# A change to a kernel

A Trainium2 kernel in raw Bass. Each change is traced through the code before it is run; then its result is given, and at the end why.

## The inputs

From the reference program:

~~~python
D_MODEL = 1024
BATCH = 1
SEQ = 512
DEPTH = 2
GRID_W = 64
CTX_LEN = 256
HEAD_DIM = 64
N_GROUPS = 4
MIX_WIDTH = D_MODEL
GROUP_WIDTH = MIX_WIDTH // N_GROUPS
GROUP_HEADS = GROUP_WIDTH // HEAD_DIM
Q_BLOCK = 128
ROPE_THETA = 10000.0
NORM_EPS = 1e-6
NEG_INF = -1e30
GQA_KV_HEADS = 2
MLA_Q_RANK = D_MODEL // 4
MLA_KV_RANK = D_MODEL // 8
MLA_NOPE_DIM = 64
MLA_ROPE_DIM = 32
MLA_V_DIM = GROUP_WIDTH // GROUP_HEADS
RWKV_DECAY_LORA = 64
RWKV_ICLR_LORA = 64
RWKV_GATE_LORA = 160
RWKV_GN_EPS = 64e-5
SWA_KV_HEADS = 2
WINDOW = 128
D_FF = 4 * D_MODEL
A_COLS = GROUP_WIDTH + 2 * GQA_KV_HEADS * HEAD_DIM
B_COLS = MLA_Q_RANK + MLA_KV_RANK + MLA_ROPE_DIM
C_COLS = 3 * GROUP_WIDTH + RWKV_DECAY_LORA + RWKV_ICLR_LORA + RWKV_GATE_LORA
D_COLS = GROUP_WIDTH + 2 * SWA_KV_HEADS * HEAD_DIM
IN_COLS = A_COLS + B_COLS + C_COLS + D_COLS
IN_CUTS = (A_COLS, A_COLS + B_COLS, A_COLS + B_COLS + C_COLS)
kernel_name = 'hybrid_parallel_group_flow_block'
~~~

The reference program's inputs, by name, type and shape:

~~~text
x: float32 [1, 512, 1024]
c: float32 [1, 1024]
ctx: float32 [1, 256, 1024]
c_ctx: float32 [1024]
w_mod: float32 [2, 1024, 6144]
b_mod: float32 [2, 6144]
g_pre_mix: float32 [2, 1024]
g_post_mix: float32 [2, 1024]
g_pre_mlp: float32 [2, 1024]
g_post_mlp: float32 [2, 1024]
w_in: float32 [2, 1024, 2496]
gqa_q_norm: float32 [2, 64]
gqa_k_norm: float32 [2, 64]
mla_q_norm: float32 [2, 256]
mla_kv_norm: float32 [2, 128]
mla_w_uq: float32 [2, 256, 384]
mla_w_ukv: float32 [2, 128, 512]
rwkv_mu: float32 [2, 1056]
rwkv_w0: float32 [2, 2, 256]
rwkv_w2: float32 [2, 2, 64, 256]
rwkv_a0: float32 [2, 2, 256]
rwkv_a2: float32 [2, 2, 64, 256]
rwkv_k_k: float32 [2, 2, 256]
rwkv_k_a: float32 [2, 2, 256]
rwkv_r_k: float32 [2, 4, 64]
rwkv_g2: float32 [2, 160, 256]
rwkv_ln_w: float32 [2, 256]
rwkv_ln_b: float32 [2, 256]
swa_sink: float32 [2, 4]
w_out: float32 [2, 1024, 1024]
w_mlp1: float32 [2, 1024, 4096]
w_mlp2: float32 [2, 4096, 1024]
~~~

## The kernel

This version passes the check below. Parts that the changes do not touch are left out, as marked.

~~~python
from contextlib import ExitStack
import concourse.bass as bass
from concourse import mybir
import numpy as np
ALU = mybir.AluOpType
ACT = mybir.ActivationFunctionType
AX = mybir.AxisListType
F32 = mybir.dt.float32
BF16 = mybir.dt.bfloat16
F32R = mybir.dt.float32r
ds = bass.ds
P = 128
DM = 1024
KT = DM // P
LAT = 512
CTX = 256
TOK = LAT + CTX
NBL, NBC = LAT // P, CTX // P
NB = NBL + NBC
DEPTH = 2
NZ = 20
NMOD = 48
SLOTS = 4
SLAB = 1024
# ... lines 25 to 44 left out
NEG = -1e30
A_Q, A_K, A_V, D_Q, D_K, D_V, C_Q, C_KV = 0, 2, 3, 4, 6, 7, 8, 10
R_R, R_K, R_V, R_WA, R_GL, R_MISC = 11, 13, 15, 17, 18, 19
LAST = DEPTH - 1
# ... lines 49 to 65 left out
W_QB, W_KB, W_VB, W_VA, W_VD = 0, 3072, 6144, 7680, 8448
W_ROPE, W_WMASK, W_UQ, W_UKV = 9472, 11520, 13056, 13824
W_P, W_PT, W_QT = 14336, 15872, 17408
# ... lines 69 to 72 left out
RM, NS_ = TN, ABR
WORK = 18432
F_SLAB = NZ * TOK
F_WORK = F_SLAB + SLOTS * SLAB
FLAT = F_WORK + WORK
W_HI, W_LO, W_SPLIT = 0, KT * TOK, 14336
def backbone(nc, xT_d, cT_d, pcol_d, constf_d, constm_d, rope_d, wmask_d, wmod_d, win_d, wout_d, w1_d, w2_d,
             uq_d, ukv_d, w2a2_d, g2_d, ln_d, smask_d, out_d):
    with ExitStack() as ctx:
# ... lines 82 to 88 left out
        hT = sb("hT", KT * TOK)
        flat = sb("flat", FLAT)
        zT, slab, work = flat[:, 0:F_SLAB], flat[:, F_SLAB:F_WORK], flat[:, F_WORK:FLAT]
# ... lines 92 to 100 left out
        omm = sb("omm", 32)
        small = sb("small", 96)
# ... lines 103 to 105 left out
        ps = ctx.enter_context(nc.psum_tensor("ps", [P, 4096], F32))
        xv = xT[:, :].rearrange("p (k t) -> p k t", k=KT)
        hv = hT[:, :].rearrange("p (k t) -> p k t", k=KT)
        zv = zT[:, :].rearrange("p (k t) -> p k t", k=NZ)
# ... lines 110 to 112 left out
        ident, ones, bd = (kf[:, k * P:(k + 1) * P] for k in (K_ID, K_ONES, K_BD))
# ... lines 114 to 121 left out
        scan_rows, tail_rows = work[:, W_SCAN:W_SCAN + 1536], work[:, 0:1024]
        def wv(at, *dims):
            n = int(np.prod(dims))
            if len(dims) == 1:
                return work[:, at:at + n]
            if len(dims) == 2:
                return work[:, at:at + n].rearrange("p (a b) -> p a b", a=dims[0])
            return work[:, at:at + n].rearrange("p (a b c) -> p a b c", a=dims[0], b=dims[1])
        qB, kB = wv(W_QB, 4, TOK), wv(W_KB, 4, TOK)
        vB, vA = wv(W_VB, NB, 256), wv(W_VA, NB, P)
        vD = wv(W_VD, 8, P)
# ... lines 133 to 139 stand in the diff
        qb = wv(W_QT, 4, P)
        kwin = zT[:, C_KV * TOK:C_KV * TOK + 384]
        mix = hT[:, 4 * TOK:6 * TOK].rearrange("p (b f) -> p b f", b=NB)
        O_AT, SPREAD_AT = 3072, 3584
        ROWS_OF = (0, 2, 1, 3, 0, 1, 2, 3, 0, 2, 1, 3)
        TILE_OF = (0, 1, 2, 3, 6, 7)
        def parts(name, over, at, cols):
            return nc.alloc_sbuf_tensor_at(name, [P, cols], F32R, offset=place[over] + 4 * at)
        wparts = parts("wparts", "work", W_SPLIT, 4 * SLAB)
# ... lines 149 to 181 left out
        HALF = [F_WORK + W_SCAN + x * SCAN_HALF for x in range(2)]
# ... lines 183 to 234 left out
        s_qa = sem("s_qa")
        s_qb = sem("s_qb")
        s_qd = sem("s_qd")
        s_kw = sem("s_kw")
        s_vw = sem("s_vw")
        s_sum = sem("s_sum")
        s_spr = sem("s_spr")
        s_spre = sem("s_spre")
        s_S = sem("s_S")
        s_nm = sem("s_nm")
        s_P = sem("s_P")
        s_es = sem("s_es")
        s_T = sem("s_T")
        s_pta = sem("s_pta")
        s_ptd = sem("s_ptd")
        s_O = sem("s_O")
        s_on = sem("s_on")
# ... lines 252 to 267 left out
        def pair(name):
# ... lines 269 to 276 left out
        s_av, s_ave = pair("s_av"), pair("s_ave")
        s_X, s_Xm, s_Tp = pair("s_X"), pair("s_Xm"), pair("s_Tp")
        s_Z, s_Za, s_Zd = pair("s_Z"), pair("s_Za"), pair("s_Zd")
        s_RM, s_R, s_N, s_Ne = pair("s_RM"), pair("s_R"), pair("s_N"), pair("s_Ne")
        s_c, s_st = sem("s_c"), sem("s_st")
        s_y, s_ye = pair("s_y"), pair("s_ye")
        s_whi = sem("s_whi")
        s_seen = sem("s_seen")
        s_sawslab = sem("s_sawslab")
        s_rout = sem("s_rout")
        s_ot = sem("s_ot")
# ... lines 288 to 299 stand in the diff
            return n == 0 or n % 2 == 1
        def streams(l):
            return ((NBL, 0), (NBC, NBL)) if l < DEPTH - 1 else ((NBL, 0),)
        SQ = 4 * KT
        STEPS = 3
        B_CTX, B_IN, B_OUT = slice(4, 6), slice(1, 3), slice(0, 4, 3)
# ... lines 306 to 308 left out
        def answered(l, s):
            return visit(l, s) - (1 if l == LAST and s > 0 else 0)
# ... lines 311 to 316 left out
        class Chain:
            def __init__(self, eng, s):
                self.eng, self.s, self.n, self.i, self.per, self.mark = eng, s, 0, None, 0, 0
            def link(self, ins):
                ins.then_inc(self.s, 1)
                self.n += 1
                if self.i is None:
                    self.eng.wait_ge(self.s, self.n)
                else:
                    self.eng.wait_ge(self.s, self.i * self.per + self.n)
            def enter(self, i, per):
                self.i, self.per, self.mark = i, per, self.n
            def leave(self, trips):
                assert self.n - self.mark == self.per, (self.n - self.mark, self.per)
                self.n = self.mark + trips * self.per
                self.i = None
# ... lines 333 to 339 left out
        def _(sp):
# ... lines 341 to 353 left out
            for l in range(DEPTH):
# ... lines 355 to 361 left out
                for dst, src in ((rope, rope_d), (wmask, wmask_d), (uq, uq_d[l]), (ukv, ukv_d[l])):
                    sp.dma_start(dst, src).then_inc(s_atab, 16)
# ... lines 364 to 394 left out
        def _(pool):
# ... lines 396 to 398 left out
            def split(q, fill, tile, hi_done=None):
                src = slab[:, q * SLAB:(q + 1) * SLAB]
# ... lines 401 to 407 left out
                pool.tensor_tensor(wlo[q % 2], src, whi[q % 2], ALU.subtract).then_inc(s_used[q], 1)
            def splits(n, per, fill, tile, hi=None):
                with pool.Fori(0, n) as i:
                    ch.enter(i, per * SLOTS if hi is None else 2)
                    for j in range(per):
                        for q in range(SLOTS):
                            k = j * SLOTS + q
                            done = None if hi is None or k < 2 else i * (2 * KT - 2) + (hi + k - 1)
# ... lines 416 to 425 left out
            for l in range(DEPTH):
# ... lines 427 to 429 left out
                pool.memset(vD[:, 0, :], 0.0)
                pool.memset(vD[:, 5, :], 0.0).then_inc(s_pads, 1)
                pool.wait_ge(s_pair, 12 * l + 2)
                pool.memset(zv[:, D_V, 0:P], 0.0)
                pool.memset(zv[:, D_V, P + LAT:TOK], 0.0).then_inc(s_pads, 1)
                pool.wait_ge(s_pair, 12 * (l + 1))
                pool.wait_ge(s_roped, 11 * (l + 1))
                pool.wait_ge(s_pads, 2 * (l + 1))
# ... lines 438 to 444 stand in the diff
                    for k in range(9)[i * 3:i * 3 + 3]:
                        z = zv[:, R_R + k, :]
                        ch.link(pool.tensor_tensor(nbs[:, 1:TOK - 1], z[:, 0:TOK - 2], z[:, 2:TOK], ALU.add))
                        pool.tensor_copy(nbs[:, 0:1], z[:, 1:2])
                        pool.tensor_copy(nbs[:, TOK - 1:TOK], z[:, TOK - 2:TOK - 1])
                        pool.tensor_copy(nbs[:, LAT - 1:LAT], z[:, LAT - 2:LAT - 1])
                        ch.link(pool.tensor_copy(nbs[:, LAT:LAT + 1], z[:, LAT + 1:LAT + 2]))
                        pool.tensor_tensor(z, z, omm[:, k:k + 1].to_broadcast([P, TOK]), ALU.mult)
                        ch.link(pool.tensor_tensor(nbs, nbs, omm[:, 9 + k:10 + k].to_broadcast([P, TOK]), ALU.mult))
                        ch.link(pool.tensor_tensor(z, z, nbs, ALU.add))
                pool.sem_inc(s_shift, 1)
                pool.wait_ge(s_on, mixed(l))
                for i, (dst, src) in enumerate(((w2a2, w2a2_d[l]), (g2a, g2_d[l, :, 0:256]), (g2b, g2_d[l, 0:32, 256:512]),
                                                (smask, smask_d))):
                    pool.dma_start(dst, src).then_inc(s_rtab, 16)
# ... lines 460 to 509 left out
        def _(act):
            nc_ = nc.scalar
            def par(l, name, k=0):
                return pcol[:, l * NPC + PC[name] + k:l * NPC + PC[name] + k + 1]
# ... lines 514 to 516 left out
            def squares(l, which, src, first=0, last=KT):
                t = TOK if which == 0 or l < DEPTH - 1 else LAT
                for k in range(first, last):
# ... lines 520 to 527 left out
                    nc_.activation(sq[:, k, 0:t], src[:, k, 0:t], ACT.Square).then_inc(s_sq, 1)
            def root(n, nb):
                act.wait_ge(s_ssq, n + 1)
                nc_.activation(rcol[:, 0:nb], ps[:, NS:NS + nb] if narrow(n) else rcol[:, 0:nb], ACT.Sqrt,
                               scale=1.0 / DM,
                               bias=eps[:, 0:1]).then_inc(s_rt, 1)
            def first_parts(l, which):
                for k in range(KT):
                    act.wait_ge(s_xn, 16 * l + 4 * which + k + 1)
                    for s, a, b in segs(l, which == 2):
                        ins = nc_.activation(pre_hi[which][:, k, a:b], hv[:, k, a:b], ACT.Identity,
                                             bias=mods[:, l, 12 * which + k, s:s + 1])
                    ins.then_inc(s_h, 1)
            for l in range(DEPTH):
                def mod_rows(done, n, bank_at, row, col):
                    act.wait_ge(done, n)
                    nc_.activation(row[:, col * 512:(col + 1) * 512], ps[:, bank_at * 512:(bank_at + 1) * 512],
                                   ACT.Copy).then_inc(s_modrow, 1)
# ... lines 546 to 564 left out
                for n, tile in enumerate(ORDER):
# ... lines 566 to 569 left out
                    nc_.activation(zv[:, tile, 0:t], ps[:, (q % 2) * 1024:(q % 2) * 1024 + t], ACT.Copy).then_inc(s_ev, 1)
                    if tile in NORMED:
                        act.wait_ge(s_ev, 1 + 60 * l + n + 1)
                        nc_.activation(zv[:, 13 + NORMED.index(tile), :], zv[:, tile, :], ACT.Square).then_inc(s_psq, 1)
                    if n == LOOPED:
                        for width, a, b in ((64, 0, 36), (256, 36, 42), (128, 42, 48)):
                            ins = nc_.activation(small[:, a:b], ps[:, AS + a:AS + b], ACT.Sqrt, scale=1.0 / width,
                                                 bias=eps[:, 0:1])
                        ins.then_inc(s_prt, 1)
                for n in range(12):
                    if n == 2:
                        act.wait_ge(s_roped, 11 * l + 6)
                        nc_.activation(kB[64:96], zv[64:96, R_MISC, :].unsqueeze(1).to_broadcast([32, 4, TOK]),
                                       ACT.Copy).then_inc(s_krc, 1)
# ... lines 584 to 597 left out
                    else:
                        ins = nc_.activation(wv(W_VB + 1024, 512), ps[:, o:o + 512], ACT.Copy)
                    ins.then_inc(s_paire, 1)
                mod_rows(s_used[SLOTS - 1], F_REST[l] + 3, 7, modrow, 1)
                act.wait_ge(s_roped, 11 * (l + 1))
                def queries(group, off):
                    if group == 1:
                        nc_.activation(qb[0:96], qB[0:96, :, ds(off, P)], ACT.Copy, scale=96.0 ** -0.5).then_inc(s_qb, 1)
                    else:
                        q, tile, done = ((qa, A_Q, s_qa), None, (qd, D_Q, s_qd))[group]
# ... lines 608 to 653 stand in the diff
                nc_.activation(zv[:, R_GL, :], zv[:, R_GL, :], ACT.Sigmoid)
                nc_.activation(zv[0:32, R_MISC, :], zv[0:32, R_MISC, :], ACT.Sigmoid).then_inc(s_gate, 1)
                for n in range(4):
                    nc_.activation(rn[:, n, :], zv[:, R_K + n % 2, :], ACT.Square, scale=par(l, "k_k", n)).then_inc(s_kkq, 1)
                mod_rows(s_used[SLOTS - 1], F_REST[l] + 4, 4, scan_rows, 0)
                for n in range(12):
                    if n == 7:
                        mod_rows(s_used[SLOTS - 1], F_REST[l] + 5, 4, scan_rows, 1)
                    if n == 2:
                        act.wait_ge(s_kks, l + 1)
                        nc_.activation(small[:, 0:48], ps[:, KS:KS + 48], ACT.Sqrt).then_inc(s_kkr, 1)
# ... lines 665 to 669 left out
                    elif n < 6:
# ... lines 671 to 673 left out
                        nc_.activation(kd[:, n - 2, :], aa[:, n - 2, :], ACT.Identity, scale=par(l, "k_a", n - 2),
                                       bias=omm[:, 16 + n:17 + n]).then_inc(s_aa, 1)
# ... lines 676 to 684 left out
                for n in range(4):
                    act.wait_ge(s_cs, 4 * l + n + 1)
                    src = sg[:, n, :] if n >= 2 else cs[:, n, :]
# ... lines 688 to 690 left out
                    nc_.activation(ei[:, n, :], src, ACT.Exp, scale=DECAY).then_inc(s_ex, 1)
                    act.wait_ge(s_dec, 4 * l + n + 1)
                    nc_.activation(cs[:, n, :], src, ACT.Exp, scale=-DECAY).then_inc(s_ex, 1)
                mod_rows(s_used[SLOTS - 1], F_REST[l] + 7, 4, scan_rows, 0)
                def masked_keys(s, x):
                    act.wait_ge(s_ak[x], visit(l, s) + 1)
                    nc_.activation(cells(-1, HALF[x] + AKR, [1, 1024]), ps[:, 2048 * x + 1024:2048 * x + 2048],
                                   ACT.Copy).then_inc(s_ake[x], 1)
# ... lines 699 to 713 left out
                def out_part(f, t):
                    if f in (4, 5):
                        act.wait_ge(s_ot, 2 * l + 2)
                        src = ps[:, 2048 + (f % 2) * 1024:2048 + (f % 2) * 1024 + t]
                    else:
                        src = hv[:, f, 0:t]
                    nc_.activation(o_hi[:, f, 0:t], src, ACT.Copy).then_inc(s_ote, 1)
                nbk = NB if l < DEPTH - 1 else NBL
                t = nbk * P
                for s in range(STEPS):
# ... lines 724 to 727 left out
                    for x in range(2):
                        act.wait_ge(s_kt[x], n + 1)
                        nc_.activation(cells(-1, HALF[x] + TOKS, [1, 1024]), ps[:, 2048 * x + 1024:2048 * x + 2048],
                                       ACT.Copy).then_inc(s_ke[x], 1)
                    for x in range(2):
                        act.wait_ge(s_an[x], n + 1)
                        nc_.activation(cells(-1, HALF[x] + AN, [1, 512]), ps[:, 2048 * x + 512:2048 * x + 1024],
                                       ACT.Copy).then_inc(s_ane[x], 1)
# ... lines 736 to 740 left out
                    for x in range(2):
                        act.wait_ge(s_av[x], n + 1)
                        nc_.activation(cells(-1, HALF[x] + AV, [1, 512]), ps[:, 2048 * x + 1536:2048 * x + 2048],
                                       ACT.Copy).then_inc(s_ave[x], 1)
# ... lines 745 to 747 left out
                    if s == 0:
                        act.wait_ge(s_bonps, l + 1)
                        nc_.activation(bon[:, :], ps[:, BONUS:BONUS + NB * 4], ACT.Copy).then_inc(s_bon, 1)
                    for x in range(2):
                        act.wait_ge(s_Z[x], n + 1)
                        nc_.activation(cells(-1, HALF[x] + ZZ, [1, 512]), ps[:, 2048 * x:2048 * x + 512],
                                       ACT.Copy).then_inc(s_Za[x], 1)
                    for x in range(2):
                        act.wait_ge(s_N[x], n + 1)
                        nc_.activation(cells(-1, HALF[x] + NS_, [1, 512]), bank(-1, 2048 * x, [512, 2], [1, 256]),
                                       ACT.Copy).then_inc(s_Ne[x], 1)
# ... lines 759 to 772 left out
                with act.Fori(0, KT // SLOTS) as i:
                    for q in range(SLOTS):
                        act.wait_ge(s_tile[q], 1 + i + (TILES * l + T_OUT + 1))
                        src = ps[:, (q % 2) * 1024:(q % 2) * 1024 + t]
                        nc_.activation(zT[:, ds(i * (SLOTS * TOK) + (KT + q) * TOK, t)], src, ACT.Square).then_inc(s_sq, 1)
                        nc_.activation(zT[:, ds(i * (SLOTS * TOK) + q * TOK, t)], src, ACT.Copy).then_inc(s_ev, 1)
# ... lines 779 to 799 left out
        def _(dve):
# ... lines 801 to 810 left out
            V.tensor_reduce(pick[:, :], ident.rearrange("p (q m) -> p m q", q=4)[:, 0:2, :], AX.X, ALU.add).then_inc(s_silu, 1)
# ... lines 812 to 820 left out
            def token_sums(n, t):
# ... lines 822 to 825 left out
                V.tensor_reduce(rcol[:, 0:t // P], own, AX.X, ALU.add).then_inc(s_ssq, 1)
            def inverse(n, t):
# ... lines 828 to 830 left out
                V.reciprocal(rcol[:, 0:t // P], rcol[:, 0:t // P]).then_inc(s_rec, 1)
# ... lines 832 to 873 left out
            for l in range(DEPTH):
# ... lines 875 to 878 left out
                ch.link(V.tensor_scalar(omm[:, 22:26], pars(l, "sink", 4), -1.0, None, ALU.mult))
# ... lines 880 to 899 left out
                for n, (tile, name) in enumerate(((A_Q, "q_norm"), (A_Q + 1, "q_norm"), (A_K, "k_norm"),
                                                  (C_Q, "cq_norm"), (C_KV, "ckv_norm"))):
                    if n == 0:
                        dve.wait_ge(s_prt, l + 1)
                        V.reciprocal(small[:, 0:48], small[:, 0:48]).then_inc(s_prec, 1)
# ... lines 905 to 910 left out
                for n, (where, tile) in enumerate(ROPES):
# ... lines 912 to 915 left out
                    x = qB[0:p, tile, 0:LAT] if where == "q" else zv[0:p, tile, 0:LAT]
                    dst = zv[:, D_V, P:P + LAT] if tile == D_K and where == 64 else x
                    o, at = turned_at(n), (W_VB if n < 7 else W_PT) + (n % 2) * LAT
                    tmp = work[0:p, at:at + LAT]
                    dve.wait_ge(s_rot, 11 * l + n + 1)
                    V.tensor_tensor(tmp, ps[0:p, o:o + LAT], rope[0:p, tab + 1, :], ALU.mult)
                    ch.link(V.tensor_tensor(x, x, rope[0:p, tab, :], ALU.mult))
                    if tile == D_K and where == 64:
                        dve.wait_ge(s_pair, 12 * l + 2)
# ... lines 925 to 985 stand in the diff
                V.reciprocal(small[:, 0:48], small[:, 0:48]).then_inc(s_krec, 1)
                for n in range(4):
                    dve.wait_ge(s_ksp, 4 * l + n + 1)
                    o = 2048 + (n % 2) * 1024
                    V.scalar_tensor_tensor(out=nkk[:, n, :], in0=zv[:, R_K + n % 2, :], scalar=omm[:, 26 + n:27 + n], in1=ps[:, o:o + TOK],
                                           op0=ALU.mult, op1=ALU.mult).then_inc(s_kkn, 1)
# ... lines 992 to 1062 left out
                def variances(sl):
                    ch.link(V.tensor_reduce(by_head(spans, sl), heads(squared, PAIR_), AX.X, ALU.add))
                    V.tensor_scalar(by_head(spans, sl), by_head(spans, sl), 1.0 / 64, GN_EPS, ALU.mult,
                                    ALU.add).then_inc(s_rout, 1)
# ... lines 1067 to 1072 left out
                def out_rest(f):
                    dve.wait_ge(s_ote, KT * l + OUT_ORDER.index(f) + 1)
                    src = ps[:, 2048 + (f % 2) * 1024:2048 + (f % 2) * 1024 + nbk * P] if f in (4, 5) else hv[:, f, 0:nbk * P]
                    V.tensor_tensor(o_lo[:, f, 0:nbk * P], src, o_hi[:, f, 0:nbk * P], ALU.subtract).then_inc(s_otl, 1)
                for s in range(STEPS):
# ... lines 1078 to 1090 left out
                    for j, half in enumerate(LEVELS):
# ... lines 1092 to 1098 left out
                        for x in range(2):
                            dve.wait_ge(s_Tp[x], 5 * n + j + 1)
                            t = cells(-1, HALF[x] + TN, [256 + half, 2], [2 * half, 128 // half], [1, half])
                            V.tensor_tensor(t, t, bank(-1, 2048 * x + 1024, [128, 2], [half, 128 // half], [1, half]),
                                            ALU.add).then_inc(s_tn[x], 1)
# ... lines 1104 to 1128 left out
                    for k in range(4 if s < STEPS - 1 else 3):
# ... lines 1130 to 1133 left out
                        add = cells(-1, HALF[x] + NS_, [384, 2], [1, 128]) if i == 0 else \
# ... lines 1135 to 1198 left out
        def _(pe):
            def mm(out, lhsT, rhs, start=True, stop=True):
                return pe.matmul(out, lhsT, rhs, start=start, stop=stop)
# ... lines 1202 to 1269 left out
            for l in range(DEPTH):
# ... lines 1271 to 1410 left out
                        rotate(n + 1)
                pe.wait_ge(s_paire, 12 * (l + 1))
                ring_row(7)
                keep_clock(0, 2)
                pe.wait_ge(s_modrow, MOD_FROM[l] + 2)
                mod_columns(modrow, 2, COL_PREP)
# ... lines 1417 to 1511 stand in the diff
                    if n == 6:
                        pe.wait_ge(s_kkn, 4 * l + 3)
                        ring_row(4)
                    if n >= 2:
                        pe.wait_ge(s_rpe, 12 * l + n - 1)
                    o = (n % 2) * 1024
                    if n < 2:
                        for b in range(NB):
                            ins = pe.transpose(ps[:, o + b * P:o + (b + 1) * P], zv[:, R_V + n, b * P:(b + 1) * P], ident)
                    elif n < 10:
# ... lines 1522 to 1809 left out
def constants():
# ... lines 1811 to 1837 left out
        before = (lambda a, b: a < b) if g == 0 else (lambda a, b: a > b)
# ... lines 1839 to 1847 left out
    wmask = np.full((NBL, P, 384), NEG, np.float32)
    key = np.arange(384)[None, :] - P
    for b in range(NBL):
        at = b * P + key
# ... lines 1852 to 1856 left out
def kernel(**inputs):
# ... lines 1858 to 1882 left out
    kf, km, rope, wmask, smask = constants()
# ... lines 1884 to 1911 left out
~~~

## The check

Each version is built for the chip and then run in the instruction-level simulator with its race detector on. The run must end, and the outputs must be finite and agree with the reference within bounds. A version can fail by a data race, a semaphore race, a deadlock, NaN or inf, wrong values, a read of memory that it has not written, or a refusal by the build. The simulator fills memory that was never written with NaN and refuses most reads of bytes that still belong to an earlier tile. The race detector takes semaphore waits and drains, with what follows from them, as order. Queue order serves between TensorE's matmuls and transposes, except in the row-tile case below; on another engine it does not order a compute instruction's write after an earlier compute instruction's read, whatever the distance. It also counts as data races, when nothing orders them, two engines on one PSUM bank and 32-partition quadrant, reads included; two matmuls from different row tiles of one tiling mode into one bank and quadrant; and two Pool instructions in which different Q7 cores both read or both write the same 16 partitions, the cores being counted from each operand's start partition. A wait on an engine's compute instruction covers its earlier compute instructions. Most reads of SBUF or PSUM bytes last written under another tensor's name are refused, padding included.

## Change 1, to the kernel above

~~~diff
--- before.py
+++ after.py
@@ -133,7 +133,8 @@
         rope = wv(W_ROPE, 4, LAT)
         wmask = wv(W_WMASK, NBL, 384)
         uq, ukv = wv(W_UQ, 2, 384), wv(W_UKV, 512)
-        prob, probT = wv(W_P, 2, TOK), wv(W_PT, 2, TOK)
+        prob = wv(W_P, 2, TOK)
+        turned_probs = (wv(W_PT, 2, TOK), hT[:, 4 * TOK:6 * TOK].rearrange("p (r t) -> p r t", r=2))
         qa, qd = (zT[:, t * TOK:t * TOK + 2 * P].rearrange("p (r t) -> p r t", r=2) for t in (C_Q, C_Q + 1))
         over_sum = zT[:, C_Q * TOK + 2 * P:C_Q * TOK + 3 * P]
         vwin = zT[:, C_KV * TOK + 384:C_KV * TOK + 768]
@@ -288,12 +289,16 @@
         s_ote = sem("s_ote")
         s_otl = sem("s_otl")
         s_out = sem("s_out")
-        def scored(l, b0):
-            return (NB * 12 + 4) * l + (12 * NBL + 2 if b0 else 0)
-        def scored_all(l):
-            return scored(l, 0) + (NB * 12 + 4 if l < LAST else NBL * 12 + 2)
-        def turned_before(l, b0):
-            return 12 * (NB * l + b0)
+        def nblocks(l):
+            return NB if l < LAST else NBL
+        def heads_before(l, b):
+            return 12 * (NB * l + b)
+        def pairs_before(l, b):
+            return 6 * (NB * l + b)
+        def pairs_of(l):
+            return [(b, p) for b in range(nblocks(l)) for p in range(6)]
+        def keys_of(b, h):
+            return CTX if b >= NBL else 640 if h >= 8 else TOK
         def mixed(l):
             return 1 + 6 * (NB * (l + 1) if l < LAST else NB * l + NBL)
         def narrow(n):
@@ -438,7 +443,7 @@
                 pool.wait_ge(s_modT, l + 1)
                 nbs = zv[:, A_V, :]
                 for i in range(NBL):
-                    pool.wait_ge(s_S, 1 + scored(l, 0) + 12 * i)
+                    pool.wait_ge(s_S, 1 + heads_before(l, i))
                     pool.tensor_copy(kwin, zv[:, D_V, i * P:i * P + 384]).then_inc(s_kw, 1)
                     pool.wait_ge(s_O, 1 + 6 * (NB * l + i))
                     pool.tensor_copy(vwin, work[:, W_VD + i * P:W_VD + i * P + 384]).then_inc(s_vw, 1)
@@ -608,46 +613,49 @@
                         nc_.activation(q, zv[:, tile:tile + 2, ds(off, P)], ACT.Copy, scale=0.125).then_inc(done, 1)
                 for group in range(3):
                     queries(group, 0)
-                for n, b0 in streams(l):
-                    nk = NB if b0 == 0 else NBC
-                    heads0, turned0 = scored(l, b0), turned_before(l, b0)
-                    def exps(h, at):
-                        w = 640 if h >= 8 and b0 == 0 else nk * P
-                        act.wait_ge(s_nm, at + (h + 1))
-                        nc_.activation(prob[:, h % 2, 0:w], ps[:, (h % 2) * 1024:(h % 2) * 1024 + w], ACT.Exp,
-                                       bias=small[:, h:h + 1], accum_out=small[:, 16 + h:17 + h]).then_inc(s_P, 1)
-                        if h >= 8:
-                            nc_.activation(small[:, 32 + h:33 + h], par(l, "sink", ROWS_OF[h]), ACT.Exp,
-                                           bias=small[:, h:h + 1]).then_inc(s_es, 1)
-                    act.wait_ge(s_T, 1 + turned0)
-                    exps(0, heads0)
-                    exps(1, heads0)
-                    with act.Fori(0, n) as i:
-                        at = i * 12 + heads0
-                        done = i * 12 + turned0
-                        def turned(h):
-                            act.wait_ge(s_T, 1 + done + (h + 1))
-                            act.wait_ge(s_O, 1 + i * 6 + (turned0 // 2 + h // 2))
-                            w = LAT if nk == NB else P
-                            nc_.activation(probT[:, h % 2, 0:w], ps[:, 2048:2048 + w], ACT.Copy).then_inc(s_pta, 1)
-                        for p in range(6):
-                            def exps_of(h):
-                                exps(h % 12, at + (12 if h >= 12 else 0))
-                            turned(2 * p)
-                            if p in (1, 2):
-                                exps_of(2 * p + 2)
-                            turned(2 * p + 1)
-                            act.wait_ge(s_spr, i * 6 + (turned0 // 2 + p + 1))
-                            act.wait_ge(s_on, 1 + i * 6 + (turned0 // 2 + p))
-                            nc_.activation(over_sum, ps[:, SPREAD_AT:SPREAD_AT + P], ACT.Copy).then_inc(s_spre, 1)
-                            if p not in (1, 2):
-                                exps_of(2 * p + 2)
-                            exps_of(2 * p + 3)
-                            if p % 2:
-                                act.wait_ge(s_S, 1 + at + 4 * (p // 2 + 1))
-                                queries(p // 2, i * P + P if b0 == 0 else (b0 + 1) * P - i * P)
-                act.wait_ge(s_P, 1 + scored_all(l))
-                act.wait_ge(s_qd, l * (NB + 1) + 1 + (NB if l < LAST else NBL))
+                def exps(b, h):
+                    w = keys_of(b, h)
+                    act.wait_ge(s_nm, heads_before(l, b) + h + 1)
+                    nc_.activation(prob[:, h % 2, 0:w], ps[:, (h % 2) * 1024:(h % 2) * 1024 + w], ACT.Exp,
+                                   bias=small[:, h:h + 1], accum_out=small[:, 16 + h:17 + h]).then_inc(s_P, 1)
+                    if h >= 8:
+                        nc_.activation(small[:, 32 + h:33 + h], par(l, "sink", ROWS_OF[h]), ACT.Exp,
+                                       bias=small[:, h:h + 1]).then_inc(s_es, 1)
+                def turned(b, h):
+                    pair = pairs_before(l, b) + h // 2
+                    act.wait_ge(s_T, 1 + heads_before(l, b) + h + 1)
+                    if pair >= 2:
+                        act.wait_ge(s_O, 1 + pair - 1)
+                    w = LAT if b < NBL else P
+                    nc_.activation(turned_probs[pair % 2][:, h % 2, 0:w], ps[:, 2048:2048 + w], ACT.Copy).then_inc(s_pta, 1)
+                def over_sums(b, p):
+                    pair = pairs_before(l, b) + p
+                    act.wait_ge(s_spr, pair + 1)
+                    act.wait_ge(s_on, 1 + pair)
+                    nc_.activation(over_sum, ps[:, SPREAD_AT:SPREAD_AT + P], ACT.Copy).then_inc(s_spre, 1)
+                act.wait_ge(s_T, 1 + heads_before(l, 0))
+                exps(0, 0)
+                exps(0, 1)
+                order = pairs_of(l)
+                for at, (b, p) in enumerate(order):
+                    then = order[at + 1] if at + 1 < len(order) else None
+                    turned(b, 2 * p)
+                    if p not in (1, 2):
+                        turned(b, 2 * p + 1)
+                    if then:
+                        exps(then[0], 2 * then[1])
+                    if p in (1, 2):
+                        turned(b, 2 * p + 1)
+                    if then:
+                        exps(then[0], 2 * then[1] + 1)
+                    if at:
+                        over_sums(*order[at - 1])
+                    if p % 2 and b < nblocks(l) - 1:
+                        act.wait_ge(s_S, 1 + heads_before(l, b) + 4 * (p // 2 + 1))
+                        queries(p // 2, (b + 1) * P)
+                over_sums(*order[-1])
+                act.wait_ge(s_P, 1 + heads_before(l, nblocks(l)))
+                act.wait_ge(s_qd, NB * l + nblocks(l))
                 act.wait_ge(s_on, mixed(l))
                 act.wait_ge(s_shift, l + 1)
                 nc_.activation(zv[0:64, R_WA, :], zv[0:64, R_WA, :], ACT.Tanh)
@@ -925,61 +933,54 @@
                     V.tensor_tensor(dst, x, tmp, ALU.add).then_inc(s_roped, 1)
                 dve.wait_ge(s_paire, 12 * (l + 1))
                 columns(2, 0, 2, COL_PREP)
-                for n, b0 in streams(l):
-                    nk = NB if b0 == 0 else NBC
-                    win = b0 == 0
-                    heads0, turned0 = scored(l, b0), turned_before(l, b0)
-                    def peak(h, at, i):
-                        dve.wait_ge(s_S, 1 + at + (h + 1))
-                        o = (h % 2) * 1024
-                        src = ps[:, o:o + (640 if h >= 8 and win else nk * P)]
-                        if h >= 8 and win:
-                            ch.link(V.tensor_tensor(ps[:, o:o + 384], ps[:, o:o + 384],
-                                                    work[:, ds(i * 384 + W_WMASK, 384)], ALU.add))
-                        nm = small[:, h:h + 1]
-                        ins = V.tensor_reduce(nm, src, AX.X, ALU.max, negate=True)
-                        if h >= 8:
-                            ch.link(ins)
-                            sink = 22 + ROWS_OF[h]
-                            V.tensor_tensor(nm, nm, omm[:, sink:sink + 1], ALU.min).then_inc(s_nm, 1)
-                        else:
-                            ins.then_inc(s_nm, 1)
-                    peak(0, heads0, None)
-                    peak(1, heads0, None)
-                    with dve.Fori(0, n) as i:
-                        at = i * 12 + heads0
-                        done = i * 12 + turned0
-                        pairs = i * 6 + turned0 // 2
-                        ch.enter(i, (8 if win else 4) + 2)
-                        def turned(h):
-                            dve.wait_ge(s_T, 1 + done + (h + 1))
-                            dve.wait_ge(s_O, 1 + pairs + h // 2)
-                            a = LAT if win else P
-                            n_ = P if h >= 8 or not win else CTX
-                            V.tensor_copy(probT[:, h % 2, a:a + n_], ps[:, 2560:2560 + n_]).then_inc(s_ptd, 1)
-                        def inverse_sums(p):
-                            sm = small[:, 16 + 2 * p:18 + 2 * p]
-                            dve.wait_ge(s_P, 1 + at + (2 * p + 2))
-                            if p >= 4:
-                                dve.wait_ge(s_es, i * 4 + (turned0 // 3 + 2 * p - 6))
-                                ch.link(V.tensor_tensor(sm, sm, small[:, 32 + 2 * p:34 + 2 * p], ALU.add))
-                            V.reciprocal(sm, sm).then_inc(s_sum, 1)
-                        def normed(p):
-                            dve.wait_ge(s_O, 1 + pairs + (p + 1))
-                            dve.wait_ge(s_spre, pairs + (p + 1))
-                            V.tensor_tensor(hT[:, ds(i * P + (TILE_OF[p] * TOK + b0 * P), P)], ps[:, O_AT:O_AT + P], over_sum,
-                                            ALU.mult).then_inc(s_on, 1)
-                        for p in range(6):
-                            turned(2 * p)
-                            inverse_sums(p)
-                            for h in (2 * p + 2, 2 * p + 3):
-                                if h % 2 and p not in (1, 2):
-                                    turned(2 * p + 1)
-                                peak(h % 12, at + (12 if h >= 12 else 0), i)
-                            if p in (1, 2):
-                                turned(2 * p + 1)
-                            normed(p)
-                        ch.leave(n)
+                def peak(b, h):
+                    dve.wait_ge(s_S, 1 + heads_before(l, b) + h + 1)
+                    o = (h % 2) * 1024
+                    src = ps[:, o:o + keys_of(b, h)]
+                    if h >= 8 and b < NBL:
+                        ch.link(V.tensor_tensor(ps[:, o:o + 384], ps[:, o:o + 384], wmask[:, b, :], ALU.add))
+                    nm = small[:, h:h + 1]
+                    ins = V.tensor_reduce(nm, src, AX.X, ALU.max, negate=True)
+                    if h >= 8:
+                        ch.link(ins)
+                        sink = 22 + ROWS_OF[h]
+                        V.tensor_tensor(nm, nm, omm[:, sink:sink + 1], ALU.min).then_inc(s_nm, 1)
+                    else:
+                        ins.then_inc(s_nm, 1)
+                def turned(b, h):
+                    pair = pairs_before(l, b) + h // 2
+                    dve.wait_ge(s_T, 1 + heads_before(l, b) + h + 1)
+                    if pair >= 2:
+                        dve.wait_ge(s_O, 1 + pair - 1)
+                    a, n_ = (P, P) if b >= NBL else (LAT, P if h >= 8 else CTX)
+                    V.tensor_copy(turned_probs[pair % 2][:, h % 2, a:a + n_], ps[:, 2560:2560 + n_]).then_inc(s_ptd, 1)
+                def inverse_sums(b, p):
+                    sm = small[:, 16 + 2 * p:18 + 2 * p]
+                    dve.wait_ge(s_P, 1 + heads_before(l, b) + 2 * p + 2)
+                    if p >= 4:
+                        dve.wait_ge(s_es, 4 * (NB * l + b) + 2 * p - 6)
+                        ch.link(V.tensor_tensor(sm, sm, small[:, 32 + 2 * p:34 + 2 * p], ALU.add))
+                    V.reciprocal(sm, sm).then_inc(s_sum, 1)
+                def normed(b, p):
+                    pair = pairs_before(l, b) + p
+                    dve.wait_ge(s_O, 1 + pair + 1)
+                    dve.wait_ge(s_spre, pair + 1)
+                    at = TILE_OF[p] * TOK + b * P
+                    V.tensor_tensor(hT[:, at:at + P], ps[:, O_AT:O_AT + P], over_sum, ALU.mult).then_inc(s_on, 1)
+                peak(0, 0)
+                peak(0, 1)
+                order = pairs_of(l)
+                for at, (b, p) in enumerate(order):
+                    then = order[at + 1] if at + 1 < len(order) else None
+                    turned(b, 2 * p)
+                    inverse_sums(b, p)
+                    if then:
+                        for h in range(2):
+                            peak(then[0], 2 * then[1] + h)
+                    turned(b, 2 * p + 1)
+                    if at:
+                        normed(*order[at - 1])
+                normed(*order[-1])
                 dve.wait_ge(s_shift, l + 1)
                 dve.wait_ge(s_kkr, l + 1)
                 ch.link(V.tensor_scalar(small[:, 0:48], small[:, 0:48], 1e-12, None, ALU.max))
@@ -1417,95 +1418,92 @@
                 pe.wait_ge(s_roped, 11 * (l + 1))
                 pe.wait_ge(s_krc, l + 1)
                 pe.wait_ge(s_pads, 2 * (l + 1))
-                for n, b0 in streams(l):
-                    win = b0 == 0
-                    nk = NB if win else NBC
-                    heads0, turned0 = scored(l, b0), turned_before(l, b0)
-                    asked = l * (NB + 1) + b0 + 1
-                    def scores(p, freed, nth):
-                        grp = p // 2
-                        if grp != 1:
-                            pe.wait_ge(s_P, 1 + freed)
-                        pe.wait_ge((s_qa, s_qb, s_qd)[grp], nth)
-                        if grp == 1:
-                            for h in (2 * p, 2 * p + 1):
-                                pe.wait_ge(s_P, freed + h % 2)
-                                o, hh = (h % 2) * 1024, ROWS_OF[h]
-                                if win:
-                                    mm(ps[:, o:o + LAT], qb[0:96, hh, :], kB[0:96, hh, 0:LAT])
-                                    o += LAT
-                                mm(ps[:, o:o + CTX], qb[0:96, hh, :], kB[0:96, hh, LAT:TOK]).then_inc(s_S, 1)
-                            return
-                        q, k = ((qa, A_K), None, (qd, D_K))[grp]
-                        if win:
-                            for g in range(2):
-                                rows = slice(64 * g, 64 * g + 64)
-                                if grp == 0:
-                                    mm(ps[:, g * 1024:g * 1024 + LAT], q[rows, p % 2, :], zv[rows, k, 0:LAT])
-                                else:
-                                    mm(ps[:, g * 1024:g * 1024 + 384], q[rows, p % 2, :], kwin[rows, :])
-                        if win and grp == 2:
-                            for g in range(2):
-                                rows = slice(64 * g, 64 * g + 64)
-                                mm(ps[:, g * 1024 + 384:g * 1024 + LAT], q[rows, p % 2, :], zv[rows, k, LAT:LAT + P])
+                def scores(b, p):
+                    win, grp, freed = b < NBL, p // 2, heads_before(l, b) + 2 * p
+                    if win and p == 4:
+                        pe.wait_ge(s_kw, NBL * l + b + 1)
+                    pe.wait_ge((s_qa, s_qb, s_qd)[grp], NB * l + b + 1)
+                    if grp == 1:
+                        for h in (2 * p, 2 * p + 1):
+                            pe.wait_ge(s_P, freed + h % 2)
+                            o, hh = (h % 2) * 1024, ROWS_OF[h]
+                            if win:
+                                mm(ps[:, o:o + LAT], qb[0:96, hh, :], kB[0:96, hh, 0:LAT])
+                                o += LAT
+                            mm(ps[:, o:o + CTX], qb[0:96, hh, :], kB[0:96, hh, LAT:TOK]).then_inc(s_S, 1)
+                        return
+                    pe.wait_ge(s_P, 1 + freed)
+                    q, k = ((qa, A_K), None, (qd, D_K))[grp]
+                    if win:
                         for g in range(2):
                             rows = slice(64 * g, 64 * g + 64)
-                            o, a = (g * 1024 + LAT, LAT + P if grp == 2 else LAT) if win else (g * 1024, LAT)
-                            mm(ps[:, o:o + TOK - a], q[rows, p % 2, :], zv[rows, k, a:TOK]).then_inc(s_S, 1)
-                    scores(0, scored(l, b0), asked)
-                    with pe.Fori(0, n) as i:
-                        at = i * 12 + heads0
-                        done = i * 12 + turned0
-                        pairs = i * 6 + turned0 // 2
-                        def turns(h):
-                            pe.wait_ge(s_P, 1 + at + (h + 1))
-                            pe.wait_ge(s_pta, 1 + done + h)
-                            pe.wait_ge(s_ptd, 1 + done + h)
-                            for b in range(5 if win and h >= 8 else nk):
-                                c = 2048 + b * (P if win else 512)
-                                ins = pe.transpose(ps[:, c:c + P], prob[:, h % 2, b * P:(b + 1) * P], ident)
-                            ins.then_inc(s_T, 1)
-                        def spread_sums(p):
-                            pe.wait_ge(s_sum, pairs + (p + 1))
-                            for g in range(2):
-                                c = 16 + 2 * p + g
-                                ins = mm(ps[64 * g:64 * g + 64, SPREAD_AT:SPREAD_AT + P],
-                                         small[:, c:c + 1].to_broadcast([P, 64]), ident)
-                            ins.then_inc(s_spr, 1)
-                        def output(p):
-                            pe.wait_ge(s_pta, 1 + done + (2 * p + 2))
-                            pe.wait_ge(s_ptd, 1 + done + (2 * p + 2))
-                            pe.wait_ge(s_on, 1 + pairs + p)
-                            grp = p // 2
-                            if win and p == 4:
-                                pe.wait_ge(s_vw, i + (NBL * l + 1))
-                            kb = list(range(NB)) if win else list(range(NBL, NB))
-                            if grp == 2 and win:
-                                kb = [None, None, None, NBL, NBL + 1]
-                            for j, b in enumerate(kb):
-                                for g in range(2):
-                                    if grp == 0:
-                                        v = vA[:, b, 64 * g:64 * g + 64]
-                                    elif grp == 1:
-                                        hh = ROWS_OF[2 * p + g]
-                                        v = vB[:, b, 64 * hh:64 * hh + 64]
-                                    elif b is None:
-                                        v = vwin[:, j * P + 64 * g:j * P + 64 * g + 64]
-                                    else:
-                                        v = vD[:, b + 2, 64 * g:64 * g + 64]
-                                    ins = mm(ps[64 * g:64 * g + 64, O_AT:O_AT + P], v, probT[:, g, j * P:(j + 1) * P],
-                                             j == 0, j == len(kb) - 1)
-                            ins.then_inc(s_O, 1)
-                        for p in range(6):
-                            turns(2 * p)
-                            if win and p == 3:
-                                pe.wait_ge(s_kw, i + (NBL * l + 1))
-                            scores((p + 1) % 6, at + (2 * p + 2), i + (asked + (1 if p == 5 else 0)))
-                            turns(2 * p + 1)
-                            spread_sums(p)
-                            output(p)
+                            if grp == 0:
+                                mm(ps[:, g * 1024:g * 1024 + LAT], q[rows, p % 2, :], zv[rows, k, 0:LAT])
+                            else:
+                                mm(ps[:, g * 1024:g * 1024 + 384], q[rows, p % 2, :], kwin[rows, :])
+                    if win and grp == 2:
+                        for g in range(2):
+                            rows = slice(64 * g, 64 * g + 64)
+                            mm(ps[:, g * 1024 + 384:g * 1024 + LAT], q[rows, p % 2, :], zv[rows, k, LAT:LAT + P])
+                    for g in range(2):
+                        rows = slice(64 * g, 64 * g + 64)
+                        o, a = (g * 1024 + LAT, LAT + P if grp == 2 else LAT) if win else (g * 1024, LAT)
+                        mm(ps[:, o:o + TOK - a], q[rows, p % 2, :], zv[rows, k, a:TOK]).then_inc(s_S, 1)
+                def turns(b, h):
+                    done = heads_before(l, b) + h
+                    pe.wait_ge(s_P, 1 + done + 1)
+                    pe.wait_ge(s_pta, 1 + done)
+                    pe.wait_ge(s_ptd, 1 + done)
+                    for k in range(keys_of(b, h) // P):
+                        c = 2048 + k * (P if b < NBL else 512)
+                        ins = pe.transpose(ps[:, c:c + P], prob[:, h % 2, k * P:(k + 1) * P], ident)
+                    ins.then_inc(s_T, 1)
+                def spread_sums(b, p):
+                    pe.wait_ge(s_sum, pairs_before(l, b) + p + 1)
+                    for g in range(2):
+                        c = 16 + 2 * p + g
+                        ins = mm(ps[64 * g:64 * g + 64, SPREAD_AT:SPREAD_AT + P],
+                                 small[:, c:c + 1].to_broadcast([P, 64]), ident)
+                    ins.then_inc(s_spr, 1)
+                def output(b, p):
+                    win, pair, done = b < NBL, pairs_before(l, b) + p, heads_before(l, b) + 2 * p + 2
+                    pe.wait_ge(s_pta, 1 + done)
+                    pe.wait_ge(s_ptd, 1 + done)
+                    pe.wait_ge(s_on, 1 + pair)
+                    grp = p // 2
+                    if win and p == 4:
+                        pe.wait_ge(s_vw, NBL * l + b + 1)
+                    kb = list(range(NB)) if win else list(range(NBL, NB))
+                    if grp == 2 and win:
+                        kb = [None, None, None, NBL, NBL + 1]
+                    for j, k in enumerate(kb):
+                        for g in range(2):
+                            if grp == 0:
+                                v = vA[:, k, 64 * g:64 * g + 64]
+                            elif grp == 1:
+                                hh = ROWS_OF[2 * p + g]
+                                v = vB[:, k, 64 * hh:64 * hh + 64]
+                            elif k is None:
+                                v = vwin[:, j * P + 64 * g:j * P + 64 * g + 64]
+                            else:
+                                v = vD[:, k + 2, 64 * g:64 * g + 64]
+                            ins = mm(ps[64 * g:64 * g + 64, O_AT:O_AT + P], v,
+                                     turned_probs[pair % 2][:, g, j * P:(j + 1) * P], j == 0, j == len(kb) - 1)
+                    ins.then_inc(s_O, 1)
+                order = pairs_of(l)
+                scores(0, 0)
+                for at, (b, p) in enumerate(order):
+                    turns(b, 2 * p)
+                    if at + 1 < len(order):
+                        scores(*order[at + 1])
+                    turns(b, 2 * p + 1)
+                    if at:
+                        spread_sums(*order[at - 1])
+                        output(*order[at - 1])
+                spread_sums(*order[-1])
+                output(*order[-1])
                 ring_row(4)
-                pe.wait_ge(s_P, 1 + scored_all(l))
+                pe.wait_ge(s_P, 1 + heads_before(l, nblocks(l)))
                 pe.wait_ge(s_on, mixed(l))
                 pe.wait_ge(s_shift, l + 1)
                 for n in range(12):
~~~

### Trace

1. Hunks in diff order.
   - Views: `probT` becomes `turned_probs`, a pair made of work at `W_PT` and hT tiles 4 and 5.
   - Helpers: `scored` and `turned_before` give way to `nblocks`, `heads_before`, `pairs_before`, `pairs_of`, `keys_of`.
   - Pool: the `s_S` threshold before the `kwin` copy changes.
   - ACT: the loop is unrolled. Per pair it does turned, exps of the next pair, then `over_sums` of the previous pair. The query refill for a block past the last is dropped.
   - DVE: unrolled, with `normed` one pair late. `ch.enter` and `ch.leave` go.
   - PE: unrolled, with `spread_sums` and `output` one pair late. PSUM used: banks 0-3 scores, 4-5 transposes, 6 (`O_AT` 3072), 7 (`SPREAD_AT` 3584).

2. Does the second buffer overlap anything live? hT tiles 4 and 5 are columns 4*768 to 6*768. `normed` writes `TILE_OF[p] * TOK + b * P` with tiles 0, 1, 2, 3, 6, 7, so it never lands there. `mix` names the same bytes under the same tensor hT. The printed PE, ACT and Pool code after attention first waits `s_on` up to `mixed(l)`, and each `s_on` follows its `s_O`. The unseen writers of `mix` are left out. Fill is complete: for latent blocks ACT writes 512 columns and DVE 256 (128 when h >= 8), and output reads 6 (or 5) blocks of 128. For context it is 128 plus 128 against 2 blocks. No unwritten byte is read.

3. Reuse of the two buffers. `turned` waits `s_O >= 1 + pair - 1`. For pair 2 that is 2, meaning output 0 is complete; for pair 37 (layer 1) it is 37, meaning outputs 0 to 35. Each time this is exactly pair - 2, the last attention reader of that buffer. Pairs 0 and 1 have no attention reader. The rope temporaries in `W_PT` precede `act.wait_ge(s_roped, 11 * (l + 1))`. That holds.

4. Counters. Layer 0 has 6 blocks and 72 heads, layer 1 has 4 blocks, and `heads_before(1, 0)` = 72, the number of `s_S`, `s_P` and `s_T` increments in layer 0. Queries: one initial call plus five refills gives 6 in layer 0, so PE waiting `NB * l + b + 1` = 7 for layer 1's first block is met by layer 1's initial call. `s_es` at p = 4 and 5 asks for 2 and 4 more than four per block, which matches four increments per block. Pool waits `1 + 12 * i` for block i's window, which covers every scoring of block i - 1. No mismatch.

5. Can the four engines lock? Trip (0,0): PE does turns(0), scores(0,1), turns(1). ACT does turned(0), turned(1), exps(2), exps(3). DVE does turned(0), inverse sums, peaks 2 and 3, turned(1). The `scores(0,1)` call needs `s_P >= 1 + 2`, both exps issued before the loop.
   For the pair after p = 1, `scores(b,2)` waits `freed + h % 2`, so head 4 waits only until head 2's exp is done. Trip (0,1): over_sums of pair 0 needs `s_spr >= 1`, which PE gives after turns(3), and turns(3) needs only turned(2). A middle trip repeats this with larger numbers. For p = 5, scores(b+1,0) needs queries issued at p = 1 of block b. No cycle appears.

6. `prob` has one slot per parity. Exps of the next even head follow turned(2p), which waits on the transpose of that slot; the odd exp follows turned(2p+1) in both branches. Banks 0-1 and 2-3 are rewritten only after the `s_P` waits in `scores`. Banks 4 and 5 are rewritten only after `s_pta` and `s_ptd` reach `1 + done`. These orders hold.

7. Bank 6: `output` waits `s_on >= 1 + pair`, so the previous `normed` has read `O_AT`. `over_sum` in zT is rewritten under the same threshold. Closed.

8. Bank 7 is written by `spread_sums`, which waits only on `pe.wait_ge(s_sum, pairs_before(l, b) + p + 1)`. It is read by ACT in `over_sums`, `nc_.activation(over_sum, ps[:, SPREAD_AT:SPREAD_AT + P], ACT.Copy)`. No line in `spread_sums` waits for `s_spre`. What orders the next write after that read?
   Middle trip `at`: PE runs turns(b, 2p+1) before `spread_sums(*order[at - 1])`. That turns call waits `s_pta >= 1 + done` with done = heads + 2p + 1, so ACT's turned(b, 2p) of trip `at` is complete. ACT issued over_sums of pair at - 2 at the end of trip at - 1, before that turned. A wait on an engine's compute instruction covers its earlier compute instructions, so the middle trips are ordered.

9. The tail after the loop has no turns between its spread and the previous one. In layer 0, N = 36. Trip 35 on PE ends with `spread_sums` and `output` of pair 34; then `spread_sums(*order[-1])` writes bank 7 for pair 35. Waits that could order it after over_sums(34) on ACT:
   - `s_sum >= 36`: DVE raises it in inverse_sums(35), in trip 35 before `normed(*order[at - 1])`, the only DVE line that waits for pair 34's `s_spre`. Its inputs, `s_P` and `s_es` for heads 10 and 11, come from ACT in trip 34, before over_sums(34).
   - `output` of pair 34: `s_pta` and `s_ptd` for pair 34's heads, and `s_on >= 35`, which is normed(33), needing over_sums(33) only.
   - turns(b, 11) in trip 35: `s_pta` covers turned(b, 10) of trip 35. ACT's order there is turned(10), turned(11), then over_sums(34), so the read comes later.

   None reaches over_sums(34). After the first of the pair's matmul groups raises `s_spr` to 35, ACT may read bank 7 while PE, after pair 34's output matmuls, overwrites the same 128 columns and partitions.

10. Does anything else close it? TensorE queue order concerns only TensorE. The semaphore that records the read, `s_spre`, is waited on by DVE alone in the printed lines. `pe.wait_ge(s_on, 1 + pair)` for pair 35 does imply the read, but it stands in `output(*order[-1])`, after the spread matmuls were already issued. The Trainium skill's PSUM page says the hardware neither arbitrates nor stalls two engines on one bank and quadrant and raises a collision, and that guarding must be by bank and quadrant. The replaced code had turns(2p + 1) before every spread, so each spread was covered by turned(2p) after the earlier read. The pipelining by one pair removes that cover only in the epilogue.

11. Operand legality: `wmask[:, b, :]` is 384 wide, matching `ps[:, o:o + 384]`, and the new hT view has the same [r, t] shape as `probT`. The `ch.link` calls outside a loop use the plain count. Nothing is refused in printed lines.

12. Weighing. Counts, buffers and progress hold. The epilogue's write of bank 7 for the last pair of layer 0 is unordered with ACT's read for the pair before, a fault by missing order whatever the timing. Wrong values could follow only if the write really overtakes the read. The forecast is a data race on PSUM at `SPREAD_AT`, met first at the end of layer 0's attention.

Verdict before the run: it fails with a data race (chance of passing: 5 in 100).

### Result

The version failed with a data race.

~~~text
PsumBankConflict: PSUM bank conflict (core 0): Activation READ(ps) and the earlier PE WRITE(ps) both use PSUM bank 7, partitions 0-31, and nothing orders them: the earlier instruction is PE instruction #2039 and engine Activation is only synchronized with PE instructions through #2034.
Prior Instruction I-8849 :  PE Matmult wait:S[s_sum]>=36 out=[dt.float32@ps_set+3584:[[4096, 64], [1, 128]]] in=[dt.float32@kf_set:[[640, 128], [1, 128]], dt.float32@small_set+26:[[96, 128], [0, 64]]] start_tensor_calc=True stop_tensor_calc=True tile_size=(128, 64) tile_position=(0, 0) 
Current Instruction I-2257 : ACT Activation wait:S[s_on]>=35 out=[dt.float32@flat_set+6400:[[37888, 128], [1, 128]]] in=[dt.float32@ps_set+3584:[[4096, 128], [1, 128]], 0, 1, 0] func=ActivationFunctionType.Copy  update:S[s_spre]++1
~~~

## Trying a fix

Steps 8 to 10 already found this: PE #2039, released by `s_sum>=36`, writes bank 7 for pair 35 unordered with `over_sums` of pair 34, the read behind `s_on>=35`. `spread_sums` must wait for `s_spre`; placed there, it also covers layer 1's tail.

~~~diff
--- before.py
+++ after.py
@@ -1461,4 +1461,5 @@
                 def spread_sums(b, p):
                     pe.wait_ge(s_sum, pairs_before(l, b) + p + 1)
+                    pe.wait_ge(s_spre, pairs_before(l, b) + p)
                     for g in range(2):
                         c = 16 + 2 * p + g
~~~

`s_spre` rises once per pair from zero, so the new threshold means every earlier spread has been read; for pair 35 it is 35. The new risk is a lock: `over_sums` of pair 34 needs only `s_spr` at 35 and `s_on` at 35, both reachable before the last spread, and middle trips already imply the wait. Layer 1 starts at 36, already reached. A second fault in later, left-out code that reuses hT tiles remains possible. Chance of passing: 88 in 100.

The patched version passed the check.

The run confirms that both layers' attention now ends without a conflict; the patched version was not run on a chip. The patch cures the fault and keeps the pipelining by one pair. In middle trips the wait repeats order that `turns` already gave, so it gives up no overlap except the faulty one in the tail. A wait just before `spread_sums(*order[-1])` would be another place to mend.

## Why change 1 failed

The deciding rule is in the check and the Trainium skill's PSUM page: two engines on one bank and quadrant need ordering. Before the change, `turns(2 * p + 1)` stood before every spread and waited for an ACT copy issued after the earlier read. On the chip the result could be wrong too: that page says a TensorE write meeting a ScalarE read raises a collision and mostly corrupts the read.

The trace in hindsight. Step 9 decided it: it named pair 35's spread against pair 34's read and eliminated `s_sum` 36, `s_on` 35 and the last `turns`. The message's `s_on` 35 is ACT's own wait before the read in `over_sums`, while the `s_on` 35 of step 9 is PE's wait in `output` of pair 34.

Step 8 is right that trips inside the loop are covered by `turns`, and step 10 that `s_on` 36 stands too late, in `output`.

Step 12 is false at "only if the write really overtakes the read": by the PSUM page a read that merely overlaps the write in time also mostly gets wrong data.

Recounting steps 3 and 4 gives the same thresholds: 2 and 37 on `s_O`, 72 heads in layer 0, 7 for the queries. The patched version differs from the failing one only in the spread wait, which supports these closings in the simulator. Step 2 leaves the writers of `mix` to left-out lines. It is inexact in saying that the PE code after attention first waits for `s_on`: `ring_row(4)` stands before that wait.

To carry over. When a software pipeline delays a stage by one trip, recheck its epilogue: list the waits that ordered each write to a reused buffer, in PSUM or SBUF, after the previous read by another engine, and see whether the last call still has such a wait before it, either its own or one that follows from others.
